# A change to a kernel

A Trainium2 kernel in raw Bass for eight cores. Each change is traced through the code before it is run; then its result is given, and at the end why.

## The inputs

From the reference program:

~~~python
D_MODEL = 1024
BATCH = 8
SEQ = 4096
DEPTH = 1
DEC_BATCH = 2
DEC_SEQ = 16384
PAST_LEN = 128
ATTN_WIDTH = D_MODEL // 2
CONV_WIDTH = D_MODEL - ATTN_WIDTH
HEAD_DIM = 64
N_ATTN_HEADS = ATTN_WIDTH // HEAD_DIM
ATTN_CONFIGS = ((128, 1), (512, 4), (2048, 16))
BLK = 64
CONV_K = 3
D_FF = ((int(math.ceil(8 * D_MODEL / 3)) + 255) // 256) * 256
IN_WIDTH = 3 * ATTN_WIDTH + 3 * CONV_WIDTH
ALPHA = (2.0 * DEPTH) ** 0.25
BETA = (8.0 * DEPTH) ** -0.25
LN_EPS = 1e-5
NEG = -1e30
kernel_name = "hymba_dilated_attn_shortconv_deepnorm_encoder"
def setup_inputs(seed: int = 0) -> dict:
    key = jax.random.key(seed)
    ks = jax.random.split(key, 16)
    f32 = jnp.float32
    nrm = lambda k, s: jax.random.normal(k, s, dtype=f32)
    return {
        "x_prompt": nrm(ks[0], (BATCH, SEQ, D_MODEL)),
        "x_sample": nrm(ks[1], (DEC_BATCH, DEC_SEQ, D_MODEL)),
        "w_in": nrm(ks[2], (D_MODEL, IN_WIDTH)) * D_MODEL ** -0.5,
        "conv_w": nrm(ks[3], (CONV_K, CONV_WIDTH)) * CONV_K ** -0.5,
        "g_attn": 1.0 + 0.02 * nrm(ks[4], (ATTN_WIDTH,)),
        "g_conv": 1.0 + 0.02 * nrm(ks[5], (CONV_WIDTH,)),
        "w_o": nrm(ks[6], (D_MODEL, D_MODEL)) * (D_MODEL ** -0.5) * BETA,
        "ln1_g": 1.0 + 0.02 * nrm(ks[7], (D_MODEL,)),
        "ln1_b": 0.02 * nrm(ks[8], (D_MODEL,)),
        "w_gate": nrm(ks[9], (D_MODEL, D_FF)) * D_MODEL ** -0.5,
        "w_up": nrm(ks[10], (D_MODEL, D_FF)) * D_MODEL ** -0.5,
        "w_down": nrm(ks[11], (D_FF, D_MODEL)) * (D_FF ** -0.5) * BETA,
        "ln2_g": 1.0 + 0.02 * nrm(ks[12], (D_MODEL,)),
        "ln2_b": 0.02 * nrm(ks[13], (D_MODEL,)),
    }
~~~

## The kernel

This version passes the check below. Parts that the changes do not touch are left out, as marked.

~~~python
import math
from contextlib import ExitStack
import numpy as np
import concourse.bass as bass
import concourse.mybir as mybir
from concourse.bass_utils import run_bass_kernel_spmd
F32 = mybir.dt.float32
BF16 = mybir.dt.bfloat16
ALU = mybir.AluOpType
AF = mybir.ActivationFunctionType
D = 1024
DFF = 2816
NF = DFF // 128
NOWN = 8192
WIN = 6144
HALO = 1024
ALPHA = 2.0 ** 0.25
LN_EPS = 1e-5
NEGB = -30000.0
NMB = 117
# ... lines 21 to 24 left out
        self.eng = eng
# ... lines 26 to 31 left out
class Prog:
    ENGS = ("tensor", "vector", "scalar", "gpsimd", "sync")
    def __init__(self, nc, es, dma_keys):
# ... lines 35 to 39 left out
        self.esem = {e: es.enter_context(nc.semaphore("pe_" + e)) for e in self.ENGS}
        self.dsem = {k: es.enter_context(nc.semaphore("dq_%d" % i)) for i, k in enumerate(dma_keys)}
# ... lines 42 to 47 left out
    def op(self, eng, fn, reads=(), writes=(), dma=None):
        o = _Op(eng, fn)
        deps = []
        for r in reads:
            w = self.last_w.get(r)
            if w is not None:
                deps.append(w)
        for wk in writes:
            w = self.last_w.get(wk)
            if w is not None:
                deps.append(w)
            deps.extend(self.readers.get(wk, ()))
        if self.barrier_deps[eng]:
            deps.extend(self.barrier_deps[eng])
            self.barrier_deps[eng] = []
        seen = set()
        for d in deps:
            if id(d) in seen:
                continue
            seen.add(id(d))
            if d.dma_key is None and d.eng == "tensor" and eng == "tensor" and dma is None:
                continue
            o.deps.append(d)
            d.signal = True
        if dma is not None:
            o.dma_key = dma
            self.dma_counts[dma] += 1
            o.dma_ord = self.dma_counts[dma]
            o.signal = True
            self.last_dma[dma] = o
        self.pending[eng].append(o)
        self.last_op[eng] = o
        for r in reads:
            self.readers.setdefault(r, []).append(o)
        for wk in writes:
            self.last_w[wk] = o
            self.readers[wk] = []
        self.nops += 1
        return o
    def flush(self, final=False):
# ... lines 88 to 102 left out
        def run(en, eng):
            waited = self.waited[en]
            for o in pend[en]:
                need = {}
                for d in o.deps:
                    if d.dma_key is not None:
                        key, val, sem = ("d", d.dma_key), 16 * d.dma_ord, dsem[d.dma_key]
                    else:
                        key, val, sem = ("e", d.eng), d.ordinal, esem[d.eng]
# ... lines 112 to 114 left out
                for key, (val, sem) in need.items():
# ... lines 116 to 118 left out
                    eng.wait_ge(sem, val)
# ... lines 120 to 122 left out
                elif o.signal:
                    inst.then_inc(esem[o.eng], 1)
            if final:
                for k, n in self.dma_counts.items():
                    if n and waited.get(("d", k), 0) < 16 * n and en in ("sync",):
                        eng.wait_ge(dsem[k], 16 * n)
# ... lines 129 to 148 left out
        for e in self.ENGS:
            self.barrier_deps[e] = list(bar)
def sl(start, n, step=1):
    return slice(start, start + (n - 1) * step + 1, step)
def build_nc(phases=("1a", "1b", "2"), dbg=False):
    SK = "ExternalOutput" if dbg else "Internal"
    nc = bass.Bass("TRN2", target_bir_lowering=False)
    dt = nc.dram_tensor
    xo = dt("xo", [NOWN, D], F32, kind="ExternalInput").ap()
    xh = dt("xh", [2 * HALO, D], F32, kind="ExternalInput").ap()
    mb_d = dt("mb", [128, 2 * NMB], F32, kind="ExternalInput").ap()
    etab_d = dt("etab", [128, 3 * 4 * 512], F32, kind="ExternalInput").ap()
    ident_d = dt("ident", [128, 128], F32, kind="ExternalInput").ap()
    w_in_d = dt("w_in", [D, 3 * D], F32, kind="ExternalInput").ap()
    w_o_d = dt("w_o", [D, D], F32, kind="ExternalInput").ap()
    w_gate_d = dt("w_gate", [D, DFF], F32, kind="ExternalInput").ap()
    w_up_d = dt("w_up", [D, DFF], F32, kind="ExternalInput").ap()
    w_down_d = dt("w_down", [DFF, D], F32, kind="ExternalInput").ap()
    cw_d = dt("cw", [128, 12], F32, kind="ExternalInput").ap()
    gcol_d = dt("gcol", [128, 8], F32, kind="ExternalInput").ap()
    lnp_d = dt("lnp", [128, 4 * D], F32, kind="ExternalInput").ap()
    lncol_d = dt("lncol", [128, 16], F32, kind="ExternalInput").ap()
    yo = dt("yo", [NOWN, D], F32, kind="ExternalOutput").ap()
    qs = dt("qs", [4, 128, NOWN], BF16, kind=SK).ap()
    ks = dt("ks", [4, 128, 2 * WIN], BF16, kind=SK).ap()
    vs = dt("vs", [4, 128, 2 * WIN], BF16, kind=SK).ap()
    ys = dt("ys", [4, 128, NOWN], BF16, kind=SK).ap()
# ... lines 176 to 186 stand in the diff
        identb = top.enter_context(nc.sbuf_tensor("identb", [128, 128], BF16))
        mbt = top.enter_context(nc.sbuf_tensor("mbt", [128, 2 * NMB], F32))
        cwt = top.enter_context(nc.sbuf_tensor("cwt", [128, 12], F32))
        gct = top.enter_context(nc.sbuf_tensor("gct", [128, 8], F32))
        lnc = top.enter_context(nc.sbuf_tensor("lnc", [128, 16], F32))
        def PS(b):
            return ("ps", b)
        P.op("sync", lambda e: e.dma_start(out=identf[:], in_=ident_d), writes=["identf"], dma="c_id")
        P.op("sync", lambda e: e.dma_start(out=mbt[:], in_=mb_d), writes=["mbt"], dma="c_mb")
        P.op("sync", lambda e: e.dma_start(out=cwt[:], in_=cw_d), writes=["cwt"], dma="c_cw")
        P.op("sync", lambda e: e.dma_start(out=gct[:], in_=gcol_d), writes=["gct"], dma="c_gc")
        P.op("sync", lambda e: e.dma_start(out=lnc[:], in_=lncol_d), writes=["lnc"], dma="c_lc")
        P.op("vector", lambda e: e.tensor_copy(out=identb[:], in_=identf[:]), reads=["identf"], writes=["identb"])
        with ExitStack() as s1:
          if "1a" in phases:
            sb = lambda name, shape, dtp: s1.enter_context(nc.sbuf_tensor("a_" + name, shape, dtp))
            ps = [s1.enter_context(nc.psum_tensor("psa%d" % i, [128, 512], F32)) for i in range(8)]
            win = sb("win", [128, 8, 3 * D], BF16)
            xt = [sb("xt%d" % i, [128, D], F32) for i in range(8)]
# ... lines 206 to 214 left out
            for cb in (1, 2, 0, 5, 3, 4):
                P.op("gpsimd", (lambda cb: lambda e: e.dma_start(out=win[:, :, cb * 512:(cb + 1) * 512], in_=w_in_d[:, cb * 512:(cb + 1) * 512].rearrange("(k p) n -> p k n", p=128)))(cb),
                     writes=[("win", cb), "win_ser"], dma="c_win")
            for f in range(NF if "nowgu" not in phases else 0):
                for g, wsrc in enumerate((w_gate_d, w_up_d)):
                    src = wsrc[:, f * 128:(f + 1) * 128].rearrange("(k p) n -> p k n", p=128)
                    dst = wgu[f, :, g * 1024:(g + 1) * 1024].rearrange("p (k n) -> p k n", k=8)
                    P.op("gpsimd", (lambda dst, src: lambda e: e.dma_start(out=dst, in_=src))(dst, src),
                         writes=[("wgu_all", (2 * f + g) % 4)], dma="wgu_c%d" % ((2 * f + g) % 4))
            P.op("vector", lambda e: e.memset(zt[:], 0.0), writes=["zt"])
            for hp in range(4):
                for side in (0, WIN - HALO):
                    for dst_t in (ks, vs):
                        P.op("sync", (lambda d_: lambda e: e.dma_start(out=d_, in_=zt[:]))(dst_t[hp, :, side:side + HALO]),
                             reads=["zt"], dma="zero")
            cnt = {"xt": 0, "st": 0, "tpb": 0, "pjb": 0, "gcs": 0, "yst": 0, "alt": 0}
            def evac(dst, src, psb, reads=(), writes=()):
                cnt["alt"] += 1
                if cnt["alt"] % 2:
# ... lines 234 to 236 left out
            def conv_finalize(c, n, slot_h, slot_g):
# ... lines 238 to 254 left out
                g0 = c * 4096 + (n - 2) * 512
# ... lines 256 to 272 left out
            def xload(ti):
                if ti >= len(all_tiles):
                    return
                c_, n_ = all_tiles[ti]
                src_, r0_ = tile_src(c_, n_)
                for tt in range(4):
                    xs = (ti * 4 + tt) % 8
# ... lines 280 to 284 left out
            for c in range(2 if "notiles" not in phases else 0):
# ... lines 286 to 293 left out
                for n in tiles:
                    own = 2 <= n <= 9
                    if own:
                        src, r0 = xo, c * 4096 + (n - 2) * 512
                    elif n < 2:
                        src, r0 = xh, n * 512
                    else:
                        src, r0 = xh, HALO + (n - 10) * 512
# ... lines 302 to 304 left out
                    for tt in range(4):
                        xs = (ti * 4 + tt) % 8
# ... lines 307 to 324 left out
                    for kind, j in groups:
# ... lines 326 to 334 left out
                        if kind == "q":
                            dst = qs[j, :, c * 4096 + (n - 2) * 512: c * 4096 + (n - 1) * 512]
                        elif kind == "k":
                            dst = ks[j, :, c * WIN + n * 512: c * WIN + (n + 1) * 512]
                        else:
                            dst = vs[j, :, c * WIN + n * 512: c * WIN + (n + 1) * 512]
                        P.op("sync", (lambda dst, ss: lambda e: e.dma_start(out=dst, in_=st[ss][:]))(dst, ss),
                             reads=[("st", ss)], dma="st%d" % ss)
                    if need_uc:
                        for j in range(4):
                            bgc = 2 + cnt["pjb"] % 6
                            cnt["pjb"] += 1
                            col0 = 2560 + j * 128
                            for k in range(8):
                                P.op("tensor", (lambda b, k, col0, xTs: lambda e: e.matmul(ps[b][:, :], lhsT=win[:, k, col0:col0 + 128], rhs=xT[xTs][:, k, :], start=(k == 0), stop=(k == 7)))(bgc, k, col0, xTs),
                                     reads=[("win", col0 // 512)] + [("xT", xTs, t_, k // 4) for t_ in range(4)], writes=[PS(bgc)])
                            gsl = cnt["gcs"] % 2
                            cnt["gcs"] += 1
                            P.op("scalar", (lambda gsl, b: lambda e: e.activation(out=gcs[gsl][:], in_=ps[b][:, :], func=AF.Copy))(gsl, bgc),
                                 writes=[PS(bgc), ("gcs", gsl)])
                            bu = 2 + cnt["pjb"] % 6
                            cnt["pjb"] += 1
                            col0 = 1536 + j * 128
                            for k in range(8):
                                P.op("tensor", (lambda b, k, col0, xTs: lambda e: e.matmul(ps[b][:, :], lhsT=win[:, k, col0:col0 + 128], rhs=xT[xTs][:, k, :], start=(k == 0), stop=(k == 7)))(bu, k, col0, xTs),
                                     reads=[("win", col0 // 512)] + [("xT", xTs, t_, k // 4) for t_ in range(4)], writes=[PS(bu)])
                            P.op("vector", (lambda hs, j, b, gsl: lambda e: e.tensor_tensor(out=hb[hs][:, j, 1:513], in0=ps[b][:, :], in1=gcs[gsl][:], op=ALU.mult))(hs, j, bu, gsl),
                                 reads=[("gcs", gsl)], writes=[PS(bu), ("hb", hs, j)])
                            if own:
                                bg = 2 + cnt["pjb"] % 6
                                cnt["pjb"] += 1
                                col0 = 2048 + j * 128
                                for k in range(8):
                                    P.op("tensor", (lambda b, k, col0, xTs: lambda e: e.matmul(ps[b][:, :], lhsT=win[:, k, col0:col0 + 128], rhs=xT[xTs][:, k, :], start=(k == 0), stop=(k == 7)))(bg, k, col0, xTs),
                                         reads=[("win", col0 // 512)] + [("xT", xTs, t_, k // 4) for t_ in range(4)], writes=[PS(bg)])
                                P.op("scalar", (lambda gs, j, b: lambda e: e.activation(out=gbb[gs][:, j, :], in_=ps[b][:, :], func=AF.Copy))(gs, j, bg),
                                     writes=[PS(bg), ("gbb", gs, j)])
                        hkeys = [("hb", hs, j) for j in range(4)]
                        if prev_h is not None and prev_h[0] == n - 1:
                            ph = prev_h[1]
                            P.op("vector", (lambda hs, ph: lambda e: e.tensor_copy(out=hb[hs][:, :, 0:1], in_=hb[ph][:, :, 512:513]))(hs, ph),
                                 reads=[("hb", ph, j) for j in range(4)], writes=[("hbg", hs)])
                            P.op("vector", (lambda hs, ph: lambda e: e.tensor_copy(out=hb[ph][:, :, 513:514], in_=hb[hs][:, :, 1:2]))(hs, ph),
                                 reads=hkeys, writes=[("hbg", ph)])
                            if 2 <= n - 1 <= 9:
                                conv_finalize(c, n - 1, ph, (n - 1) % 2)
                        else:
                            P.op("vector", (lambda hs: lambda e: e.memset(hb[hs][:, :, 0:1], 0.0))(hs), writes=[("hbg", hs)])
                        prev_h = (n, hs)
                        if c == 0 and n == 9:
# ... lines 385 to 390 stand in the diff
            ps = [None] * 8
            for i in (0, 1, 4, 5, 6, 7):
                ps[i] = s2.enter_context(nc.psum_tensor("psb%d" % i, [128, 512], F32))
            psb16 = {i: s2.enter_context(nc.psum_tensor("psh%d" % i, [128, 1024], BF16)) for i in (2, 3)}
            et = sb("et", [128, 3 * 4, 2, 256], BF16)
            Qp = [sb("Qp%d" % i, [128, 2, 4096], BF16) for i in range(2)]
            Kp = [sb("Kp%d" % i, [128, WIN], BF16) for i in range(2)]
            Vp = [sb("Vp%d" % i, [128, WIN], BF16) for i in range(2)]
# ... lines 399 to 403 left out
            P.op("gpsimd", lambda e: e.dma_start(out=et[:].rearrange("p a h n -> p (a h n)"), in_=etab_d), writes=["et"], dma="c_et")
# ... lines 405 to 409 left out
            bsmall = "bsmall" in phases
# ... lines 411 to 447 left out
            def front(u, U):
# ... lines 449 to 463 left out
                else:
                    P.op("scalar", (lambda vsl, tbk: lambda e: e.activation(out=Va[vsl][:, :].rearrange("p (a b) -> p a b", b=192)[:, :, 0:64],
                                                                         in_=psb16[tbk][:, 0:128].rearrange("p (a b) -> p a b", b=64), func=AF.Copy))(vsl, tbk),
                         writes=[PS(tbk), ("Va", vsl)])
                P.op("tensor", (lambda sbk, lp, kw, qo, N, d: lambda e: e.matmul(
                    ps[sbk][:, 0:2 * N].rearrange("p (h n) -> p h n", h=2), lhsT=Kp[lp][:, sl(kw, 128, d)],
                    rhs=Qp[lp][:, :, sl(qo, N, d)], start=True, stop=True))(sbk, lp, kw, qo, N, d),
                    reads=[("Kp", lp), ("Qp", lp), ("QpZ", lp)], writes=[PS(sbk)])
                P.op("scalar", (lambda psl, sbk, N, mbc: lambda e: e.activation(
                    out=PT[psl][:, :, 0:N], in_=ps[sbk][:, 0:2 * N].rearrange("p (h n) -> p h n", h=2),
                    func=AF.Exp, bias=mbt[:, mbc:mbc + 1], scale=0.125))(psl, sbk, N, mbc),
                    reads=["mbt"], writes=[PS(sbk), ("PT", psl)])
                P.op("vector" if u % 4 == 3 else "gpsimd", (lambda psl, N, di, hp, e0: lambda e: e.tensor_tensor(
                    out=PT[psl][:, :, 0:N], in0=PT[psl][:, :, 0:N], in1=et[:, di * 4 + hp, :, e0:e0 + N], op=ALU.mult))(psl, N, di, hp, e0),
                    reads=["et"], writes=[("PT", psl)])
            def back(u, U):
                vsl, psl = u % 8, u % 8
                c0, N, jj, ntile, d, Q, q0, di = U["c0"], U["N"], U["jj"], U["ntile"], U["d"], U["Q"], U["q0"], U["di"]
                for h2, pacc in ((0, U["pa"]), (1, U["pb"])):
                    P.op("tensor", (lambda pacc, h2, vsl, psl, c0, N, jj, ntile: lambda e: e.matmul(
                        ps[pacc][:, c0:c0 + N], lhsT=Va[vsl][:, h2 * 128:(h2 + 1) * 128], rhs=PT[psl][:, h2, 0:N],
                        start=(jj == 0), stop=(jj == ntile - 1), skip_group_check=True))(pacc, h2, vsl, psl, c0, N, jj, ntile),
                        reads=[("Va", vsl), ("VaO", vsl), ("PT", psl)], writes=[PS(pacc)])
                if U["last_of_blk"]:
                    for h2, pacc in ((0, U["pa"]), (1, U["pb"])):
                        if di == 0:
                            P.op("vector", (lambda h2, pacc, q0, Q, d: lambda e: e.tensor_copy(out=acc[h2][:, sl(q0, Q, d)], in_=ps[pacc][:, 0:Q]))(h2, pacc, q0, Q, d),
                                 writes=[PS(pacc), ("acc", h2)])
                        else:
                            P.op("vector", (lambda h2, pacc, q0, Q, d: lambda e: e.tensor_tensor(out=acc[h2][:, sl(q0, Q, d)], in0=ps[pacc][:, 0:Q], in1=acc[h2][:, sl(q0, Q, d)], op=ALU.add))(h2, pacc, q0, Q, d),
                                 writes=[PS(pacc), ("acc", h2)])
                if U["last_of_hp"]:
                    c, hp = U["c"], U["hp"]
                    asl = U["lp"]
                    for cc in range(4):
                        csl = slice(cc * 1024, (cc + 1) * 1024)
                        P.op("scalar", (lambda csl: lambda e: e.activation(out=rec[0:64, :], in_=acc[0][64:128, csl], func=AF.Ln))(csl), reads=[("acc", 0)], writes=["recA"])
                        P.op("scalar", lambda e: e.activation(out=rec[0:64, :], in_=rec[0:64, :], func=AF.Exp, scale=-1.0), writes=["recA"])
                        P.op("vector", (lambda asl, csl: lambda e: e.tensor_tensor(out=At[asl][0:64, csl], in0=acc[0][0:64, csl], in1=rec[0:64, :], op=ALU.mult))(asl, csl),
                             reads=[("acc", 0), "recA"], writes=[("At", asl)])
                        P.op("scalar", (lambda csl: lambda e: e.activation(out=rec[64:128, :], in_=acc[1][0:64, csl], func=AF.Ln))(csl), reads=[("acc", 1)], writes=["recB"])
                        P.op("scalar", lambda e: e.activation(out=rec[64:128, :], in_=rec[64:128, :], func=AF.Exp, scale=-1.0), writes=["recB"])
                        P.op("vector", (lambda asl, csl: lambda e: e.tensor_tensor(out=At[asl][64:128, csl], in0=acc[1][64:128, csl], in1=rec[64:128, :], op=ALU.mult))(asl, csl),
                             reads=[("acc", 1), "recB"], writes=[("At", asl)])
                    P.op("sync", (lambda asl, hp, c: lambda e: e.dma_start(out=ats[hp, :, c * 4096:(c + 1) * 4096], in_=At[asl][:]))(asl, hp, c),
                         reads=[("At", asl)], dma="at%d" % asl)
            SKEW = 4
            for i in range(len(units) + SKEW):
                if i < len(units):
                    front(i, units[i])
                if i - SKEW >= 0:
# ... lines 515 to 557 stand in the diff
            def tick():
                for it_ in deferred:
                    it_[0] -= 1
                due = [it_ for it_ in deferred if it_[0] <= 0]
# ... lines 562 to 729 stand in the diff
        P.flush(final=True)
    return nc
def _etab():
    slopes = np.array([2.0 ** (-8.0 * (h + 1) / 8) for h in range(8)], dtype=np.float64)
    a = np.arange(128)[:, None]
    b = np.arange(256)[None, :]
    band = ((b - a) >= 0) & ((b - a) <= 128)
    dist = np.abs(b - a - 64).astype(np.float64)
# ... lines 738 to 743 left out
def _maskbias(valid):
    mb = np.zeros((128, 2 * NMB), dtype=np.float32)
    a = np.arange(128)
    for c in range(2):
        col = c * NMB
        for d, (k00, ntile) in zip(CFG, ((960, 33), (192, 9), (0, 3))):
            for r in range(d):
                for j in range(ntile):
                    w = (k00 + 128 * j + a) * d + r
                    mb[:, col] = np.where(valid[c][w], 0.0, NEGB)
                    col += 1
        assert col == (c + 1) * NMB
    return mb
_NC_CACHE = {}
def kernel(x_prompt, x_sample, w_in, conv_w, g_attn, g_conv, w_o, ln1_g, ln1_b, w_gate, w_up, w_down, ln2_g, ln2_b):
# ... lines 759 to 763 left out
    cw = f32(np.asarray(conv_w).reshape(3, 4, 128).transpose(2, 1, 0).reshape(128, 12))
    gcol = f32(np.concatenate([np.asarray(g_attn), np.asarray(g_conv)]).reshape(8, 128).T)
    lnp = f32(np.broadcast_to(np.stack([np.asarray(ln1_g), np.asarray(ln1_b), np.asarray(ln2_g), np.asarray(ln2_b)]).reshape(1, 4 * D), (128, 4 * D)))
    lncol = f32(np.concatenate([np.asarray(ln1_g).reshape(8, 128), np.asarray(ln1_b).reshape(8, 128)], axis=0).T)
    shared = {"lncol": lncol, "etab": etab, "ident": ident, "w_in": f32(w_in), "w_o": f32(w_o), "w_gate": f32(w_gate), "w_up": f32(w_up),
              "w_down": f32(w_down), "cw": cw, "gcol": gcol, "lnp": lnp}
    in_maps = []
    for c in range(8):
        s, qd = c // 4, c % 4
        own0 = 4096 * qd
        xo = np.concatenate([x_prompt[c], x_sample[s, own0:own0 + 4096]], axis=0)
        xh = np.zeros((2 * HALO, D), dtype=np.float32)
# ... lines 776 to 792 left out
    for c in range(8):
        yo = np.asarray(res.results[c]["yo"], dtype=np.float32)
# ... lines 795 to 798 left out
~~~

## The check

Each version is built for the chip and then run in the instruction-level simulator with its race detector on. The run must end, and the outputs must be finite and agree with the reference within bounds. A version can fail by a data race, a semaphore race, a deadlock, NaN or inf, wrong values, a read of memory that it has not written, or a refusal by the build. The simulator fills memory that was never written with NaN and refuses most reads of bytes that still belong to an earlier tile.

## Change 1, to the kernel above

~~~diff
--- before.py
+++ after.py
@@ -176,11 +176,11 @@
     ats = dt("ats", [4, 128, NOWN], BF16, kind=SK).ap()
     wgu = dt("wgu", [NF, 128, 2 * 8 * 128], BF16, kind=SK).ap()
     dma_keys = (["xt%d" % i for i in range(8)] + ["st%d" % i for i in range(12)] + ["yst0", "yst1", "zero"]
-                + ["c_%s" % n for n in ("mb", "et", "id", "cw", "gc", "ln", "win", "wo", "wo2", "wd", "lc")]
+                + ["c_%s" % n for n in ("mb", "et", "id", "cw", "gc", "ln", "win", "wo", "wo2", "lc")]
                 + ["wgu_c%d" % i for i in range(4)]
                 + ["ld_q0", "ld_q1", "ld_k0", "ld_k1", "ld_v0", "ld_v1", "at0", "at1"]
-                + ["a2_0", "a2_1", "y2_0", "y2_1", "x2_0", "x2_1", "x2_2", "x2_3", "wr0", "wr1", "wr2", "wr3",
-                   "o2_0", "o2_1"])
+                + ["a2_0", "y2_0", "x2_0", "x2_1", "x2_2", "wr0", "wr1", "wr2", "wr3",
+                   "o2_0", "o2_1"] + ["c_wd%d" % i for i in range(NF // 2)])
     with ExitStack() as top:
         P = Prog(nc, top, dma_keys)
         identf = top.enter_context(nc.sbuf_tensor("identf", [128, 128], F32))
@@ -385,6 +385,14 @@
                             P.op("vector", (lambda hs: lambda e: e.memset(hb[hs][:, :, 513:514], 0.0))(hs), writes=[("hbg", hs)])
                             conv_finalize(c, 9, hs, 9 % 2)
             P.flush()
+        wo = top.enter_context(nc.sbuf_tensor("c_wo", [128, 8, D], BF16))
+        wr = [top.enter_context(nc.sbuf_tensor("c_wr%d" % i, [128, 2, 8, 128], BF16)) for i in range(4)]
+        wos = [top.enter_context(nc.sbuf_tensor("c_wos%d" % i, [128, D], F32)) for i in range(2)]
+        for j in range(8):
+            P.op("sync", (lambda j: lambda e: e.dma_start(out=wos[j % 2][:], in_=w_o_d[j * 128:(j + 1) * 128, :]))(j), writes=[("wos", j % 2)], dma="c_wo" if j % 2 == 0 else "c_wo2")
+            P.op("vector", (lambda j: lambda e: e.tensor_scalar(out=wo[:, j, :], in0=wos[j % 2][:], scalar1=gct[:, j:j + 1], scalar2=None, op0=ALU.mult))(j), reads=[("wos", j % 2), "gct"], writes=[("wo", j)])
+        for i in range(4):
+            P.op("sync", (lambda i: lambda e: e.dma_start(out=wr[i][:].rearrange("p g k n -> p (g k n)"), in_=wgu[i, :, :]))(i), writes=[("wr", i)], dma="wr%d" % i)
         with ExitStack() as s2:
           if "1b" in phases:
             sb = lambda name, shape, dtp: s2.enter_context(nc.sbuf_tensor("b_" + name, shape, dtp))
@@ -515,43 +523,44 @@
                     back(i - SKEW, units[i - SKEW])
             P.flush()
         with ExitStack() as s3:
-          if "2" in phases:
             sb = lambda name, shape, dtp: s3.enter_context(nc.sbuf_tensor("c_" + name, shape, dtp))
-            ps = [s3.enter_context(nc.psum_tensor("psc%d" % i, [128, 512], F32)) for i in range(8)]
+            NPAIR = 4
+            pp = [s3.enter_context(nc.psum_tensor("psc%d" % i, [128, 2, 512], F32)) for i in range(NPAIR)]
             wd = sb("wd", [128, NF, D], BF16)
-            wo = sb("wo", [128, 8, D], BF16)
             lnp = sb("lnp", [128, 4, D], F32)
-            wr = [sb("wr%d" % i, [128, 2, 8, 128], BF16) for i in range(4)]
-            A2 = [sb("A2_%d" % i, [128, 4, 512], BF16) for i in range(2)]
-            Y2 = [sb("Y2_%d" % i, [128, 4, 512], BF16) for i in range(2)]
-            sq = sb("sq", [128, 8, 512], BF16)
+            A2 = sb("A2", [128, 4, 512], BF16)
+            Y2 = sb("Y2", [128, 4, 512], BF16)
+            sqA = sb("sqA", [128, 4, 512], BF16)
+            sqB = sb("sqB", [128, 4, 512], BF16)
             ones = sb("ones", [128, 2], BF16)
+            mhalf = sb("mhalf", [128, 8], F32)
             x2 = [sb("x2_%d" % i, [128, D], F32) for i in range(3)]
-            x1 = sb("x1", [128, 6, D], F32)
+            NX1 = 7
+            x1 = [sb("x1_%d" % i, [128, D], F32) for i in range(NX1)]
+            x1b = [sb("x1b%d" % i, [128, D], BF16) for i in range(2)]
             zb = sb("zb", [128, D], F32)
             zb2 = sb("zb2", [128, D], F32)
-            wof = zb2
             x1T = sb("x1T", [128, 8, 512], BF16)
             hT = sb("hT", [128, NF, 512], BF16)
             sg = [sb("sg%d" % i, [128, 512], F32) for i in range(2)]
             ob = [sb("ob%d" % i, [128, D], F32) for i in range(2)]
-            rs = sb("rs", [128, 8], F32)
+            rs = [sb("rs%d" % i, [128, 8], F32) for i in range(2)]
             stats = [sb("stats%d" % i, [128, 2, 6], F32) for i in range(2)]
             mv = [sb("mv%d" % i, [128, 2], F32) for i in range(2)]
-            sc = [sb("sc%d" % i, [128, 4], F32) for i in range(2)]
+            sc = [sb("sc%d" % i, [128, 2], F32) for i in range(2)]
+            EPS1 = LN_EPS / (ALPHA * ALPHA)
+            NB = NOWN // 512
+            cnt = {"pair": 0, "x2": 0, "ob": 0}
+            def next_pair():
+                i = cnt["pair"] % NPAIR
+                cnt["pair"] += 1
+                return i
+            def mm(out, lhsT, rhs, start, stop, reads, writes):
+                P.op("tensor", lambda e: e.matmul(out, lhsT=lhsT, rhs=rhs, start=start, stop=stop), reads=reads, writes=writes)
+            def load(dst, src, writes, dma, eng="sync"):
+                P.op(eng, lambda e: e.dma_start(out=dst, in_=src), writes=writes, dma=dma)
             P.op("vector", lambda e: e.memset(ones[:], 1.0), writes=["ones"])
-            def phase2_setup_rest():
-                for j in range(8):
-                    stg, skeys = (zb, [("zb", 0), ("zb", 1)]) if j % 2 == 0 else (zb2, [("zb2", 0), ("zb2", 1)])
-                    P.op("sync", (lambda j, stg: lambda e: e.dma_start(out=stg[:], in_=w_o_d[j * 128:(j + 1) * 128, :]))(j, stg), writes=skeys, dma="c_wo" if j % 2 == 0 else "c_wo2")
-                    P.op("vector", (lambda j, stg: lambda e: e.tensor_scalar(out=wo[:, j, :], in0=stg[:], scalar1=gct[:, j:j + 1], scalar2=None, op0=ALU.mult))(j, stg),
-                         reads=skeys + ["gct"], writes=[("wo", j)])
-                P.op("sync", lambda e: e.dma_start(out=lnp[:].rearrange("p a n -> p (a n)"), in_=lnp_d), writes=["lnp"], dma="c_ln")
-                for f0 in range(0, NF, 2):
-                    P.op("gpsimd", (lambda f0: lambda e: e.dma_start(out=wd[:, f0:f0 + 2, :], in_=w_down_d[f0 * 128:(f0 + 2) * 128, :].rearrange("(f p) n -> p f n", p=128)))(f0),
-                         writes=["wd"], dma="c_wd")
-            cnt = {"x2": 0, "wr": 0, "gb": 0, "db": 0, "ob": 0, "alt": 0}
-            EPS1 = LN_EPS / (ALPHA * ALPHA)
+            P.op("vector", lambda e: e.memset(mhalf[:], -0.5), writes=["mhalf"])
             deferred = []
             def defer(n, fn):
                 deferred.append([n, fn])
@@ -562,168 +571,151 @@
                 for it_ in due:
                     deferred.remove(it_)
                     it_[1]()
-            def layernorm(src, dst, gi, eps, src_keys, dst_key, gb_eng, si, apply_gb=True, pre=None, post=None, delay=0):
+            def ln_stats(src, src_keys, eps, si):
                 st_, mv_, sc_ = stats[si], mv[si], sc[si]
                 kk = lambda n: (n, si)
-                def stage_a():
-                    if pre is not None:
-                        pre()
-                    for hh in range(2):
-                        P.op("vector", (lambda hh: lambda e: e.bn_stats(out=st_[:, hh, :], in_=src[:, hh * 512:(hh + 1) * 512]))(hh),
-                             reads=src_keys, writes=[kk("stats%d" % hh)])
-                    P.op("vector", lambda e: e.bn_aggr(out=mv_[:], in_=st_[:].rearrange("p a s -> p (a s)")), reads=[kk("stats0"), kk("stats1")], writes=[kk("mv")])
-                    P.op("vector", lambda e: e.tensor_scalar(out=sc_[:, 0:1], in0=mv_[:, 1:2], scalar1=eps, scalar2=None, op0=ALU.add), reads=[kk("mv")], writes=[kk("sc0")])
-                def stage_b():
-                    P.op("scalar", lambda e: e.activation(out=sc_[:, 1:2], in_=sc_[:, 0:1], func=AF.Sqrt), reads=[kk("sc0")], writes=[kk("sc1")])
-                def stage_c():
-                    P.op("vector", lambda e: e.reciprocal(out=sc_[:, 2:3], in_=sc_[:, 1:2]), reads=[kk("sc1")], writes=[kk("sc2")])
-                    P.op("vector", lambda e: e.scalar_tensor_tensor(out=sc_[:, 3:4], in0=mv_[:, 0:1], scalar=-1.0, in1=sc_[:, 2:3], op0=ALU.mult, op1=ALU.mult), reads=[kk("mv"), kk("sc2")], writes=[kk("sc3")])
-                    P.op("vector", lambda e: e.tensor_scalar(out=dst, in0=src, scalar1=sc_[:, 2:3], scalar2=sc_[:, 3:4], op0=ALU.mult, op1=ALU.add), reads=[kk("sc2"), kk("sc3")] + list(src_keys), writes=[dst_key])
-                    if apply_gb:
-                        P.op(gb_eng, lambda e: e.tensor_tensor(out=dst, in0=dst, in1=lnp[:, gi, :], op=ALU.mult), reads=["lnp"], writes=[dst_key])
-                        P.op(gb_eng, lambda e: e.tensor_tensor(out=dst, in0=dst, in1=lnp[:, gi + 1, :], op=ALU.add), reads=["lnp"], writes=[dst_key])
-                    if post is not None:
-                        post()
-                if delay < 0:
-                    stage_a(); stage_b(); stage_c()
-                else:
-                    if delay == 0:
-                        stage_a()
-                    else:
-                        defer(delay, stage_a)
-                    defer(delay + 1, stage_b)
-                    defer(delay + 2, stage_c)
-            NB = NOWN // 512 if "p2small" not in phases else 2
+                for hh in range(2):
+                    P.op("vector", (lambda hh: lambda e: e.bn_stats(out=st_[:, hh, :], in_=src[:, hh * 512:(hh + 1) * 512]))(hh), reads=src_keys, writes=[kk("stats%d" % hh)])
+                P.op("vector", lambda e: e.bn_aggr(out=mv_[:], in_=st_[:].rearrange("p a s -> p (a s)")), reads=[kk("stats0"), kk("stats1")], writes=[kk("mv")])
+                P.op("vector", lambda e: e.tensor_scalar(out=sc_[:, 0:1], in0=mv_[:, 1:2], scalar1=eps, scalar2=None, op0=ALU.add), reads=[kk("mv")], writes=[kk("sc0")])
+                P.op("gpsimd", lambda e: e.tensor_tensor(out=sc_[:, 1:2], in0=sc_[:, 0:1], in1=mhalf[:, 0:1], op=ALU.pow), reads=[kk("sc0"), "mhalf"], writes=[kk("sc1")])
+            def ln_apply(dst, dst_key, src, src_keys, gi, si):
+                mv_, sc_ = mv[si], sc[si]
+                kk = lambda n: (n, si)
+                P.op("vector", lambda e: e.tensor_scalar(out=dst, in0=src, scalar1=mv_[:, 0:1], scalar2=sc_[:, 1:2], op0=ALU.subtract, op1=ALU.mult), reads=[kk("mv"), kk("sc1")] + src_keys, writes=[dst_key])
+                P.op("gpsimd", lambda e: e.tensor_tensor(out=dst, in0=dst, in1=lnp[:, gi, :], op=ALU.mult), reads=["lnp"], writes=[dst_key])
+                P.op("gpsimd", lambda e: e.tensor_tensor(out=dst, in0=dst, in1=lnp[:, gi + 1, :], op=ALU.add), reads=["lnp"], writes=[dst_key])
+            def front_load(tb):
+                g0 = tb * 512
+                for j in range(4):
+                    load(A2[:, j, :], ats[j, :, g0:g0 + 512], ["A2"], "a2_0")
+                    load(Y2[:, j, :], ys[j, :, g0:g0 + 512], ["Y2"], "y2_0")
+            def x2_load(tb, tt):
+                g, xs = tb * 512 + tt * 128, (tb * 4 + tt) % 3
+                load(x2[xs][:], xo[g:g + 128, :], [("x2", xs)], "x2_%d" % xs)
+            def front_sq(tb):
+                P.op("scalar", lambda e: e.activation(out=sqA[:], in_=A2[:], func=AF.Square), reads=["A2"], writes=["sqA"])
+                P.op("gpsimd", lambda e: e.tensor_tensor(out=sqB[:], in0=Y2[:], in1=Y2[:], op=ALU.mult), reads=["Y2"], writes=["sqB"])
+            def front_ssq(tb):
+                pi, ri = next_pair(), tb % 2
+                for tt in range(4):
+                    for ab, s_, k_ in ((0, sqA, "sqA"), (1, sqB, "sqB")):
+                        for j in range(4):
+                            mm(pp[pi][:, 0, tt * 2 + ab:tt * 2 + ab + 1], s_[:, j, tt * 128:(tt + 1) * 128], ones[:, 0:1], j == 0, j == 3, [k_, "ones"], [PS((pi, 0))])
+                P.op("vector", lambda e: e.tensor_scalar(out=rs[ri][:], in0=pp[pi][:, 0, 0:8], scalar1=ALPHA * ALPHA / 512.0, scalar2=LN_EPS * ALPHA * ALPHA, op0=ALU.mult, op1=ALU.add), writes=[PS((pi, 0)), ("rs", ri)])
+                P.op("gpsimd", lambda e: e.tensor_tensor(out=rs[ri][:], in0=rs[ri][:], in1=mhalf[:], op=ALU.pow), reads=["mhalf"], writes=[("rs", ri)])
+            def front_mix(tb, tt):
+                xs, xsl, ri = (tb * 4 + tt) % 3, (tb * 4 + tt) % NX1, tb % 2
+                for half in range(2):
+                    pi = next_pair()
+                    hsl = slice(half * 512, (half + 1) * 512)
+                    for ab, s_, k_ in ((0, A2, "A2"), (1, Y2, "Y2")):
+                        for j in range(4):
+                            mm(pp[pi][:, ab, :], s_[:, j, tt * 128:(tt + 1) * 128], wo[:, ab * 4 + j, hsl], j == 0, j == 3, [k_, ("wo", ab * 4 + j)], [PS((pi, ab))])
+                    P.op("vector", (lambda pi, hsl: lambda e: e.scalar_tensor_tensor(out=zb[:, hsl], in0=pp[pi][:, 0, :], scalar=rs[ri][:, 2 * tt:2 * tt + 1], in1=x2[xs][:, hsl], op0=ALU.mult, op1=ALU.add))(pi, hsl), reads=[("rs", ri), ("x2", xs)], writes=[PS((pi, 0)), ("zb", half)])
+                    P.op("vector", (lambda pi, hsl: lambda e: e.scalar_tensor_tensor(out=zb[:, hsl], in0=pp[pi][:, 1, :], scalar=rs[ri][:, 2 * tt + 1:2 * tt + 2], in1=zb[:, hsl], op0=ALU.mult, op1=ALU.add))(pi, hsl), reads=[("rs", ri)], writes=[PS((pi, 1)), ("zb", half)])
+                zk = [("zb", 0), ("zb", 1)]
+                ln_stats(zb, zk, EPS1, 0)
+                def apply():
+                    ln_apply(x1[xsl][:], ("x1", xsl), zb[:], zk, 0, 0)
+                def cast():
+                    xb = (tb * 4 + tt) % 2
+                    P.op("scalar", lambda e: e.activation(out=x1b[xb][:], in_=x1[xsl][:], func=AF.Copy), reads=[("x1", xsl)], writes=[("x1b", xb)])
+                return apply, cast
+            def front_tr(tb, tt):
+                xb, pi = (tb * 4 + tt) % 2, next_pair()
+                pv = pp[pi][:, 0, :].bitcast(BF16)
+                for k in range(8):
+                    P.op("tensor", (lambda k: lambda e: e.transpose(out=pv[:, k * 128:(k + 1) * 128], in_=x1b[xb][:, k * 128:(k + 1) * 128], identity=identb[:]))(k), reads=[("x1b", xb), "identb"], writes=[PS((pi, 0))])
+                P.op("scalar", lambda e: e.activation(out=x1T[:, :, tt * 128:(tt + 1) * 128], in_=pv.rearrange("p (k t) -> p k t", k=8), func=AF.Copy), writes=[PS((pi, 0)), ("x1T", tt)])
             x1T_keys = [("x1T", tt) for tt in range(4)]
-            def front_start(tb):
-                g0, bs = tb * 512, tb % 2
-                for j in range(4):
-                    P.op("sync", (lambda j, bs, g0: lambda e: e.dma_start(out=A2[bs][:, j, :], in_=ats[j, :, g0:g0 + 512]))(j, bs, g0), writes=[("A2", bs)], dma="a2_%d" % bs)
-                    P.op("sync", (lambda j, bs, g0: lambda e: e.dma_start(out=Y2[bs][:, j, :], in_=ys[j, :, g0:g0 + 512]))(j, bs, g0), writes=[("Y2", bs)], dma="y2_%d" % bs)
-                x2_load(tb, 0)
-                x2_load(tb, 1)
-            def front_sq(tb):
-                bs = tb % 2
-                P.op("scalar", (lambda bs: lambda e: e.activation(out=sq[:, 0:4, :], in_=A2[bs][:], func=AF.Square))(bs), reads=[("A2", bs)], writes=["sqA"])
-                P.op("gpsimd", (lambda bs: lambda e: e.tensor_tensor(out=sq[:, 4:8, :], in0=Y2[bs][:], in1=Y2[bs][:], op=ALU.mult))(bs), reads=[("Y2", bs)], writes=["sqB"])
-            def front_ssq(tb):
-                for tt in range(4):
-                    for ab in range(2):
-                        for j in range(4):
-                            P.op("tensor", (lambda tt, ab, j: lambda e: e.matmul(ps[3][:, tt * 2 + ab:tt * 2 + ab + 1], lhsT=sq[:, ab * 4 + j, tt * 128:(tt + 1) * 128], rhs=ones[:, 0:1], start=(j == 0), stop=(j == 3)))(tt, ab, j),
-                                 reads=["sqA" if ab == 0 else "sqB", "ones"], writes=[PS(3)])
-                P.op("vector", lambda e: e.tensor_scalar(out=rs[:], in0=ps[3][:, 0:8], scalar1=ALPHA * ALPHA / 512.0, scalar2=LN_EPS * ALPHA * ALPHA, op0=ALU.mult, op1=ALU.add), writes=[PS(3), "rs"])
-                P.op("scalar", lambda e: e.activation(out=rs[:], in_=rs[:], func=AF.Sqrt), writes=["rs"])
-                P.op("vector", lambda e: e.reciprocal(out=rs[:], in_=rs[:]), writes=["rs"])
-            def x2_load(tb, tt):
-                xs = (tb * 4 + tt) % 3
-                g = tb * 512 + tt * 128
-                P.op("sync", (lambda xs, g: lambda e: e.dma_start(out=x2[xs][:], in_=xo[g:g + 128, :]))(xs, g), writes=[("x2", xs)], dma="x2_%d" % xs)
-            def front_mix(tb, tt, immediate=False):
-                g0, bs = tb * 512, tb % 2
-                xs = (tb * 4 + tt) % 3
-                for ab, src2 in ((0, A2[bs]), (1, Y2[bs])):
-                    for half in range(2):
-                        b = ab * 2 + half
-                        for j in range(4):
-                            P.op("tensor", (lambda b, src2, j, tt, ab, half: lambda e: e.matmul(ps[b][:, :], lhsT=src2[:, j, tt * 128:(tt + 1) * 128], rhs=wo[:, ab * 4 + j, half * 512:(half + 1) * 512], start=(j == 0), stop=(j == 3)))(b, src2, j, tt, ab, half),
-                                 reads=[("A2", bs) if ab == 0 else ("Y2", bs), ("wo", ab * 4 + j)], writes=[PS(b)])
-                def stt():
-                    for half in range(2):
-                        hsl = slice(half * 512, (half + 1) * 512)
-                        P.op("vector", (lambda half, hsl, xs, tt: lambda e: e.scalar_tensor_tensor(out=zb[:, hsl], in0=ps[half][:, :], scalar=rs[:, 2 * tt:2 * tt + 1], in1=x2[xs][:, hsl], op0=ALU.mult, op1=ALU.add))(half, hsl, xs, tt),
-                             reads=["rs", ("x2", xs)], writes=[PS(half), ("zb", half)])
-                        P.op("vector", (lambda half, hsl, tt: lambda e: e.scalar_tensor_tensor(out=zb[:, hsl], in0=ps[2 + half][:, :], scalar=rs[:, 2 * tt + 1:2 * tt + 2], in1=zb[:, hsl], op0=ALU.mult, op1=ALU.add))(half, hsl, tt),
-                             reads=["rs"], writes=[PS(2 + half), ("zb", half)])
-                    if tt + 2 < 4:
-                        x2_load(tb, tt + 2)
-                xsl = (tb * 4 + tt) % 6
-                layernorm(zb[:], x1[:, xsl, :], 0, EPS1, [("zb", 0), ("zb", 1)], ("x1", xsl), "gpsimd", 0, apply_gb=False, pre=stt, delay=(-1 if immediate else 1))
-            def front_tr(tb, tt):
-                xsl = (tb * 4 + tt) % 6
-                for kg in range(2):
-                    b = 6 + kg
-                    for kk in range(4):
-                        k = kg * 4 + kk
-                        P.op("tensor", (lambda b, kk, k, xsl: lambda e: e.transpose(out=ps[b][:, kk * 128:(kk + 1) * 128], in_=x1[:, xsl, k * 128:(k + 1) * 128], identity=identf[:]))(b, kk, k, xsl),
-                             reads=[("x1", xsl), "identf"], writes=[PS(b)])
-                    for kk in range(4):
-                        k = kg * 4 + kk
-                        cnt["alt"] += 1
-                        if cnt["alt"] % 2:
-                            P.op("scalar", (lambda b, kk, k, tt: lambda e: e.activation(out=x1T[:, k, tt * 128:(tt + 1) * 128], in_=ps[b][:, kk * 128:(kk + 1) * 128], func=AF.Identity, bias=lnc[:, 8 + k:9 + k], scale=lnc[:, k:k + 1]))(b, kk, k, tt),
-                                 reads=["lnc"], writes=[PS(b), ("x1T", tt)])
-                        else:
-                            P.op("vector", (lambda b, kk, k, tt: lambda e: e.tensor_scalar(out=x1T[:, k, tt * 128:(tt + 1) * 128], in0=ps[b][:, kk * 128:(kk + 1) * 128], scalar1=lnc[:, k:k + 1], scalar2=lnc[:, 8 + k:9 + k], op0=ALU.mult, op1=ALU.add))(b, kk, k, tt),
-                                 reads=["lnc"], writes=[PS(b), ("x1T", tt)])
-                P.op("gpsimd", (lambda xsl: lambda e: e.tensor_tensor(out=x1[:, xsl, :], in0=x1[:, xsl, :], in1=lnp[:, 0, :], op=ALU.mult))(xsl), reads=["lnp"], writes=[("x1", xsl)])
-                P.op("gpsimd", (lambda xsl: lambda e: e.tensor_tensor(out=x1[:, xsl, :], in0=x1[:, xsl, :], in1=lnp[:, 1, :], op=ALU.add))(xsl), reads=["lnp"], writes=[("x1", xsl)])
             def wload(gidx):
-                if gidx >= NB * NF:
-                    return
-                ws, f = gidx % 4, gidx % NF
-                P.op("sync", (lambda ws, f: lambda e: e.dma_start(out=wr[ws][:].rearrange("p g k n -> p (g k n)"), in_=wgu[f, :, :]))(ws, f), writes=[("wr", ws)], dma="wr%d" % ws)
-            def gateup(tb, hooks=()):
-                for f in range(NF):
-                    for hf, hfn in hooks:
-                        if hf == f:
-                            hfn()
-                    gidx = tb * NF + f
-                    ws = gidx % 4
-                    gbk = 4 + 2 * (gidx % 2)
-                    for g in range(2):
-                        for k in range(8):
-                            P.op("tensor", (lambda gbk, g, k, ws: lambda e: e.matmul(ps[gbk + g][:, :], lhsT=wr[ws][:, g, k, :], rhs=x1T[:, k, :], start=(k == 0), stop=(k == 7)))(gbk, g, k, ws),
-                                 reads=[("wr", ws)] + x1T_keys, writes=[PS(gbk + g)])
-                    wload(gidx + 4)
-                    sgs = f % 2
-                    P.op("scalar", (lambda sgs, gbk: lambda e: e.activation(out=sg[sgs][:], in_=ps[gbk][:, :], func=AF.Silu))(sgs, gbk), writes=[PS(gbk), ("sg", sgs)])
-                    P.op("vector", (lambda sgs, gbk, f: lambda e: e.tensor_tensor(out=hT[:, f, :], in0=ps[gbk + 1][:, :], in1=sg[sgs][:], op=ALU.mult))(sgs, gbk, f),
-                         reads=[("sg", sgs)], writes=[PS(gbk + 1), ("hT", f)])
-                    tick()
+                if gidx < NB * NF:
+                    ws, f = gidx % 4, gidx % NF
+                    load(wr[ws][:].rearrange("p g k n -> p (g k n)"), wgu[f, :, :], [("wr", ws)], "wr%d" % ws)
+            def gateup(tb, f):
+                gidx = tb * NF + f
+                ws, pi, sgs = gidx % 4, next_pair(), f % 2
+                for g in range(2):
+                    for k in range(8):
+                        mm(pp[pi][:, g, :], wr[ws][:, g, k, :], x1T[:, k, :], k == 0, k == 7, [("wr", ws)] + x1T_keys, [PS((pi, g))])
+                wload(gidx + 4)
+                P.op("scalar", lambda e: e.activation(out=sg[sgs][:], in_=pp[pi][:, 0, :], func=AF.Silu), writes=[PS((pi, 0)), ("sg", sgs)])
+                P.op("vector", lambda e: e.tensor_tensor(out=hT[:, f, :], in0=pp[pi][:, 1, :], in1=sg[sgs][:], op=ALU.mult), reads=[("sg", sgs)], writes=[PS((pi, 1)), ("hT", f)])
             def down(tb, tt):
-                g0 = tb * 512
+                pi, xsl = next_pair(), (tb * 4 + tt) % NX1
+                g, os_ = tb * 512 + tt * 128, cnt["ob"] % 2
+                cnt["ob"] += 1
+                zk = [("zb2", 0), ("zb2", 1)]
                 for half in range(2):
-                    b = 4 + half
-                    xsl = (tb * 4 + tt) % 6
                     hsl = slice(half * 512, (half + 1) * 512)
                     for f in range(NF):
-                        P.op("tensor", (lambda b, f, tt, half: lambda e: e.matmul(ps[b][:, :], lhsT=hT[:, f, tt * 128:(tt + 1) * 128], rhs=wd[:, f, half * 512:(half + 1) * 512], start=(f == 0), stop=(f == NF - 1)))(b, f, tt, half),
-                             reads=[("hT", f), "wd"], writes=[PS(b)])
-                        if f == 10 or f == NF - 1:
+                        mm(pp[pi][:, half, :], hT[:, f, tt * 128:(tt + 1) * 128], wd[:, f, hsl], f == 0, f == NF - 1, [("hT", f), ("wd", f // 2)], [PS((pi, half))])
+                        if f == 10:
                             tick()
-                    P.op("vector", (lambda b, hsl, xsl: lambda e: e.scalar_tensor_tensor(out=zb2[:, hsl], in0=x1[:, xsl, hsl], scalar=ALPHA, in1=ps[b][:, :], op0=ALU.mult, op1=ALU.add))(b, hsl, xsl),
-                         reads=[("x1", xsl)], writes=[PS(b), ("zb2", half)])
-            def down_ln(tb, tt):
-                g = tb * 512 + tt * 128
-                os_ = cnt["ob"] % 2
-                cnt["ob"] += 1
+                    P.op("vector", (lambda half, hsl: lambda e: e.scalar_tensor_tensor(out=zb2[:, hsl], in0=x1[xsl][:, hsl], scalar=ALPHA, in1=pp[pi][:, half, :], op0=ALU.mult, op1=ALU.add))(half, hsl), reads=[("x1", xsl)], writes=[PS((pi, half)), ("zb2", half)])
+                    if half == 0:
+                        tick()
+                ln_stats(zb2, zk, LN_EPS, 1)
                 def store():
-                    P.op("sync", (lambda os_, g: lambda e: e.dma_start(out=yo[g:g + 128, :], in_=ob[os_][:]))(os_, g), reads=[("ob", os_)], dma="o2_%d" % os_)
-                layernorm(zb2[:], ob[os_][:], 2, LN_EPS, [("zb2", 0), ("zb2", 1)], ("ob", os_), "gpsimd", 1, post=store, delay=0)
-            front_start(0)
-            for g in range(4):
-                wload(g)
-            phase2_setup_rest()
+                    P.op("sync", lambda e: e.dma_start(out=yo[g:g + 128, :], in_=ob[os_][:]), reads=[("ob", os_)], dma="o2_%d" % os_)
+                defer(2, lambda: ln_apply(ob[os_][:], ("ob", os_), zb2[:], zk, 2, 1))
+                defer(5, store)
+                tick()
+            def mix_deferred(tb, tt):
+                apply, cast = front_mix(tb, tt)
+                defer(2, apply)
+                defer(5, cast)
+            load(lnp[:].rearrange("p a n -> p (a n)"), lnp_d, ["lnp"], "c_ln")
+            front_load(0)
+            x2_load(0, 0)
+            x2_load(0, 1)
+            x2_load(0, 2)
+            for f0 in range(0, NF, 2):
+                load(wd[:, f0:f0 + 2, :], w_down_d[f0 * 128:(f0 + 2) * 128, :].rearrange("(f p) n -> p f n", p=128), [("wd", f0 // 2)], "c_wd%d" % (f0 // 2), eng="gpsimd")
             front_sq(0)
             front_ssq(0)
             for tt in range(4):
-                front_mix(0, tt, immediate=True)
-                front_tr(0, tt)
+                apply, cast = front_mix(0, tt)
+                apply()
+                cast()
+                if tt == 0:
+                    x2_load(0, 3)
+                if tt > 0:
+                    front_tr(0, tt - 1)
+            front_tr(0, 3)
             for tb in range(NB):
                 nxt = tb + 1 < NB
-                if nxt:
-                    gateup(tb, hooks=((1, (lambda tb: lambda: front_start(tb + 1))(tb)), (6, (lambda tb: lambda: front_sq(tb + 1))(tb)), (9, (lambda tb: lambda: front_ssq(tb + 1))(tb)),
-                                      (13, (lambda tb: lambda: front_mix(tb + 1, 0))(tb)), (18, (lambda tb: lambda: front_mix(tb + 1, 1))(tb))))
-                else:
-                    gateup(tb)
+                for f in range(NF):
+                    if nxt:
+                        if f == 1:
+                            front_load(tb + 1)
+                            x2_load(tb + 1, 0)
+                            x2_load(tb + 1, 1)
+                            x2_load(tb + 1, 2)
+                        if f == 4:
+                            front_sq(tb + 1)
+                        if f == 6:
+                            front_ssq(tb + 1)
+                        if f in (9, 13):
+                            mix_deferred(tb + 1, (f - 9) // 4)
+                        if f == 13:
+                            x2_load(tb + 1, 3)
+                        if f == 17:
+                            mix_deferred(tb + 1, 2)
+                    gateup(tb, f)
+                    tick()
                 for tt in range(4):
                     down(tb, tt)
                     if nxt:
-                        if tt < 2:
-                            front_mix(tb + 1, tt + 2)
-                        front_tr(tb + 1, tt)
-                    down_ln(tb, tt)
+                        if tt == 0:
+                            front_tr(tb + 1, 0)
+                            front_tr(tb + 1, 1)
+                            mix_deferred(tb + 1, 3)
+                        if tt == 1:
+                            front_tr(tb + 1, 2)
+                        if tt == 3:
+                            front_tr(tb + 1, 3)
             while deferred:
                 tick()
             P.flush()
~~~

### Trace

1. Hunks in order.
 - dma_keys: `c_wd`, `a2_1`, `y2_1` and `x2_3` go; `c_wd0`..`c_wd10` come.
 - After phase 1a: `wo`, `wr` x4 and `wos` x2 are allocated on `top`; `wo` is scaled there and `wr` preloaded.
 - Phase 2 allocation: four PSUM pairs `pp`; single A2/Y2; sqA/sqB; `mhalf`; seven x1; two x1b; two rs.
 - Layernorm: the reciprocal square root moves to gpsimd `ALU.pow`.
 - Front path: bf16 casts into `x1b`, then transposes into a bitcast PSUM view.
 - gateup/down use `next_pair()`; the deferral schedule is rewritten.

2. DMA keys. Used: `a2_0`, `y2_0`, `x2_0..2`, `c_wd0..10`, `wr0..3`, `c_wo`, `c_wo2`, `o2_0/1`, `c_ln`. `x2_%d` uses `% 3`, so slot 3 never appears. `c_wd%d` with f0//2 runs 0..10, and NF // 2 = 11. Every key exists.

3. The early `wo` loads. `wos[j % 2]` is written by DMA under `("wos", j % 2)` and read by the vector op under that key. At j=2 the DMA depends on the j=0 reader, because `deps.extend(self.readers.get(wk, ()))` adds it. The `wr` preload reads `wgu`, written in phase 1a on `wgu_c*`. It rests on `self.barrier_deps[e] = list(bar)`; the lines that form `bar` are left out.

4. PSUM. One `[128, 2, 512]` F32 tensor is 4096 bytes per partition, or two banks; four make 16 KiB, all eight banks. `pp[pi][:, g, :]` is 2048 bytes, exactly one bank, as the Trainium skill's PSUM page requires of a matmul output. Phase 1b's PSUM tensors are on `s2` and closed. The transpose view has 1024 bf16 in one bank, with even runs of 128, so pairs align. The space holds.

5. SBUF: do the tensors hoisted to `top` still fit beside phase 2? Per partition in bytes, on `top` from this change:
 - wo: 8*1024*2 = 16384
 - wr: 4 * (2*8*128*2 = 4096) = 16384
 - wos: 2*4096 = 8192
 - sum 40960

 Older `top` tensors: identf 512, identb 256, mbt 936, cwt 48, gct 32, lnc 64, sum 1848.

6. Phase 2 tensors on `s3`, with running total:
 - wd 22*1024*2 = 45056
 - lnp 16384: 61440
 - A2, Y2, sqA, sqB at 4096 each: 77824
 - x2, 3*4096: 90112
 - x1, 7*4096 = 28672: 118784
 - x1b, 2*2048: 122880
 - zb and zb2: 131072
 - x1T 8192: 139264
 - hT 22*512*2 = 22528: 161792
 - sg 4096: 165888
 - ob 8192: 174080
 - ones 4, mhalf 32, rs 64, stats 96, mv 16, sc 16: 174308

 Total 174308 + 40960 + 1848 = 217116 bytes, before any padding.

7. The limit. The Trainium skill's SBUF page gives 224 KiB active less a 16 KiB descriptor scratch: about 208 KiB. The sum is about 4,300 bytes over. Cross-check with the version before: wd 45056, wo, lnp and wr 49152, A2 and Y2 16384, sq 8192, x2 12288, x1 24576, zb and zb2 8192, x1T 8192, hT 22528, sg 4096, ob 8192 make 206848. With 180 small bytes and 1848 on `top` that is 208876, which fits with about 4,000 to spare. The new version grows by 8240, mostly the 8192 of `wos`, which nothing releases: it is entered with `top.enter_context`. A2/Y2 save 8192, but the seventh x1 and the two x1b spend it again. The allocation of phase 2 therefore cannot be placed.

8. Phase 1b has the same hoisted 40960 beside it. Printed there: et 12288, Qp 32768, Kp 24576, Vp 24576. The allocations of acc, At, rec, PT and Va are left out, so no total is formed.

9. Would the schedule be right if space were granted? `x1b` has two slots, `xb = (tb * 4 + tt) % 2`. For the next block, mix 0 is issued at f=9. Its cast is deferred by 5 and the ticks after f=9,10,11,12,13 release it at f=13, into slot 0. Mix 1 at f=13 casts at f=17 into slot 1. Mix 2 at f=17 casts after the tick of f=21, into slot 0.

10. `front_tr(tb + 1, 0)` comes only inside the `down` loop, at tt == 0, after gateup f=21. It reads `x1b[0]`, which by then holds tile 2. The dependency tracker orders the two casts and the transpose as issued, so this is no race; it is the wrong tile. `x1T` columns 0:128 of every block from tb=1 on would carry tile 2's activations, giving finite wrong FFN outputs. Block 0 is clean: there the cast of tile 2 follows `front_tr(0, 0)`, issued at tt=1.

11. Is `zb` overwritten before its apply? Mix at f=9 has its apply deferred by 2, released at f=10; the next mix is at f=13. The apply of mix 3 also falls before any later mix. `mv[0]` and `sc[0]` have the same spacing. That closes.

12. x2 slots: `x2_load(tb + 1, 3)` shares slot with tile 0 of that block and is issued at f=13, after mix 0 at f=9; its DMA depends on the earlier readers. x1 ring of 7: down(tb,0) reads slot (4tb)%7. Tile 3 of block tb+1 is index 4tb+7, the same slot, applied after that down's reads are issued. That order holds as well.

13. In phase 2 gpsimd's compute touches sc_, mhalf, rs, lnp, Y2, sqB, x1 and ob, all SBUF, never PSUM. The Trainium skill does not say whether `ALU.pow` is accepted in a gpsimd `tensor_tensor`; no finding is taken from it.

14. Ranking. Two faults stand. The SBUF overrun of about 4,300 bytes is met while the kernel is being built, before any instruction runs. The stale `x1b[0]` tile would give wrong values on every schedule, but only if the build let phase 2 be placed, for instance with a smaller scratch reservation than 16 KiB. The forecast is that the build will refuse the kernel for lack of SBUF space.

Verdict before the run: the build refuses it (chance of passing: 2 in 100).

### Result

The version was refused by the build.

~~~text
AssertionError: ran out of SBUF while allocating tensor c_ob0 (dt.float32[128, 1024]); need 4096B, have 4032B (base=225312, top=229344)
  line 781, in kernel: _NC_CACHE["nc"] = build_nc()
  line 546, in build_nc: ob = [sb("ob%d" % i, [128, D], F32) for i in range(2)]
  line 526, in <lambda>: sb = lambda name, shape, dtp: s3.enter_context(nc.sbuf_tensor("c_" + name, shape, dtp))
~~~

## Trying a fix

Step 7 found it: `wos` on `top` holds 8192 bytes. At `c_ob0`, base=225312 leaves 4032 below 229344; `ob` and later tiles, padded to 32, need 8512. Scoping `wos` to `s2` supplies the 4480 missing. Step 10's stale `x1b` tile needs a third slot.

~~~diff
--- before.py
+++ after.py
@@ -388,11 +388,11 @@
         wo = top.enter_context(nc.sbuf_tensor("c_wo", [128, 8, D], BF16))
         wr = [top.enter_context(nc.sbuf_tensor("c_wr%d" % i, [128, 2, 8, 128], BF16)) for i in range(4)]
-        wos = [top.enter_context(nc.sbuf_tensor("c_wos%d" % i, [128, D], F32)) for i in range(2)]
-        for j in range(8):
+        with ExitStack() as s2:
+          wos = [s2.enter_context(nc.sbuf_tensor("c_wos%d" % i, [128, D], F32)) for i in range(2)]
+          for j in range(8):
             P.op("sync", (lambda j: lambda e: e.dma_start(out=wos[j % 2][:], in_=w_o_d[j * 128:(j + 1) * 128, :]))(j), writes=[("wos", j % 2)], dma="c_wo" if j % 2 == 0 else "c_wo2")
             P.op("vector", (lambda j: lambda e: e.tensor_scalar(out=wo[:, j, :], in0=wos[j % 2][:], scalar1=gct[:, j:j + 1], scalar2=None, op0=ALU.mult))(j), reads=[("wos", j % 2), "gct"], writes=[("wo", j)])
-        for i in range(4):
+          for i in range(4):
             P.op("sync", (lambda i: lambda e: e.dma_start(out=wr[i][:].rearrange("p g k n -> p (g k n)"), in_=wgu[i, :, :]))(i), writes=[("wr", i)], dma="wr%d" % i)
-        with ExitStack() as s2:
           if "1b" in phases:
             sb = lambda name, shape, dtp: s2.enter_context(nc.sbuf_tensor("b_" + name, shape, dtp))
@@ -538,5 +538,5 @@
             NX1 = 7
             x1 = [sb("x1_%d" % i, [128, D], F32) for i in range(NX1)]
-            x1b = [sb("x1b%d" % i, [128, D], BF16) for i in range(2)]
+            x1b = [sb("x1b%d" % i, [128, D], BF16) for i in range(3)]
             zb = sb("zb", [128, D], F32)
             zb2 = sb("zb2", [128, D], F32)
@@ -620,9 +620,9 @@
                     ln_apply(x1[xsl][:], ("x1", xsl), zb[:], zk, 0, 0)
                 def cast():
-                    xb = (tb * 4 + tt) % 2
+                    xb = (tb * 4 + tt) % 3
                     P.op("scalar", lambda e: e.activation(out=x1b[xb][:], in_=x1[xsl][:], func=AF.Copy), reads=[("x1", xsl)], writes=[("x1b", xb)])
                 return apply, cast
             def front_tr(tb, tt):
-                xb, pi = (tb * 4 + tt) % 2, next_pair()
+                xb, pi = (tb * 4 + tt) % 3, next_pair()
                 pv = pp[pi][:, 0, :].bitcast(BF16)
                 for k in range(8):
~~~

Releasing `wos` frees 8192 bytes in phase 2 and the third `x1b` slot takes 2048, so about 1664 bytes stay spare; phase 1b's peak is unchanged. Tiles 0, 1 and 2 hold separate slots, and tile 3 is cast only after tile 0's transpose. The bitcast PSUM view and `ALU.pow` on gpsimd have never been built here, and the flush barrier that now guards the reused bytes is partly left out; these are the risks. Chance of passing: 77 in 100.

The patched version passed the check.

The run confirms that phase 2 now fits and that the outputs agree; the patched version was not run on a chip. The patch cures the build fault and gives up no early load: `wo` is still scaled before phase 1b. Staging in `zb` and `zb2` would also fit, but later. The third `x1b` slot was not run alone, so its need rests on the deferral count. The padding to 32 is inferred.

## Why change 1 failed

The rule comes from the message: tensors live at one time must end at or below the allocator's `top`, and a tensor stays allocated until its own stack closes. Before the change the staging borrowed `zb` and `zb2`, so it cost nothing. The second rule is that a slot ring must hold every tile cast before the first one is read; the old `x1` ring of six, transposed directly, gave that.

On a chip. The build refuses this version, so no program exists and nothing reaches a chip.

The trace in hindsight. The forecast of a refusal by the build was right, and steps 5 to 7 decided it, with a limit drawn from the 16 KiB scratch. The message puts the top 32 bytes under 224 KiB and the base 16616 bytes above the plain sizes through `sg`. That fits a 16 KiB reservation at the bottom plus small tensors and padding, though the message does not itemise it. The result also bears on step 8's open sum: phase 1b's allocations fitted, since the failure came later. Step 3's barrier rests on left-out lines. Step 13's doubt about `ALU.pow` is settled for the build and simulator by the patched version, which passed with it. The second fault, in steps 9 and 10, was never run by itself; in the patched version `% 3` gives tiles 0, 1 and 2 separate `x1b` slots.

To carry over. When staging buffers or weights are hoisted to an outer stack so that loads start earlier, add up every tensor live in each later phase, and check where the staging buffers are released. When a transpose is moved later than its cast, count how many tiles are cast before the first one is read.
